# A change to a kernel

A Trainium2 kernel in Tile. Each change is traced through the code before it is run; then its result is given, and at the end why.

## The inputs

From the reference program:

~~~python
D_MODEL = 1024
BATCH = 1
SEQ = 1024
DEPTH = 1
MIX_W = D_MODEL // 2
NSA_HEAD_DIM = 64
NSA_HEADS = MIX_W // NSA_HEAD_DIM
NSA_KV_GROUPS = 2
NSA_HPG = NSA_HEADS // NSA_KV_GROUPS
NSA_KV_W = NSA_KV_GROUPS * NSA_HEAD_DIM
NSA_CMP_BLOCK = 32
NSA_CMP_STRIDE = 16
NSA_CMP_HIDDEN = 256
NSA_SEL_BLOCK = 64
NSA_N_SEL = 16
NSA_WINDOW = 512
Q_BLOCK = 128
NSA_IN = MIX_W + 6 * NSA_KV_W + 3 * NSA_HEADS
RWKV_HEAD_DIM = 64
RWKV_HEADS = MIX_W // RWKV_HEAD_DIM
RWKV_DECAY_RANK = 64
RWKV_AAA_RANK = 64
RWKV_GATE_RANK = 128
RWKV_VRES_RANK = 32
RWKV_LN_EPS = 64e-5
RWKV_IN = 3 * MIX_W + RWKV_DECAY_RANK + RWKV_AAA_RANK + RWKV_GATE_RANK
GDN_HEAD_DIM = 128
GDN_HEADS = MIX_W // GDN_HEAD_DIM
GDN_CONV = 4
GDN_CHUNK = 64
GDN_IN = 4 * MIX_W + 2 * GDN_HEADS
GATE_IN = 3 * D_MODEL
D_IN = NSA_IN + RWKV_IN + GDN_IN + GATE_IN
D_FF = 4 * D_MODEL
EPS = 1e-6
NEG = -1e30
FORCE = 1e4
kernel_name = 'hybrid_nsa_rwkv7_gdn_block'
_first_inputs = setup_inputs
~~~

The reference program's inputs, by name, type and shape:

~~~text
x: float32 [1, 1024, 1024]
norm_mix_g: float32 [1, 1024]
w_in: float32 [1, 1024, 8224]
nsa_q_norm: float32 [1, 64]
nsa_k_norm: float32 [1, 3, 64]
nsa_cmp_pos: float32 [1, 2, 32, 64]
nsa_cmp_w1: float32 [1, 2, 2048, 256]
nsa_cmp_w2: float32 [1, 2, 256, 64]
rwkv_mu: float32 [1, 1792]
rwkv_w0: float32 [1, 512]
rwkv_w_up: float32 [1, 64, 512]
rwkv_a0: float32 [1, 512]
rwkv_a_up: float32 [1, 64, 512]
rwkv_g_up: float32 [1, 128, 512]
rwkv_k_k: float32 [1, 512]
rwkv_k_a: float32 [1, 512]
rwkv_r_k: float32 [1, 512]
rwkv_ln_w: float32 [1, 512]
rwkv_ln_b: float32 [1, 512]
rwkv_v0: float32 [0, 512]
rwkv_vres_down: float32 [0, 1024, 32]
rwkv_vres_up: float32 [0, 32, 512]
gdn_conv_w: float32 [1, 4, 1536]
gdn_a_log: float32 [1, 4]
gdn_dt_bias: float32 [1, 4]
gdn_norm_w: float32 [1, 128]
w_branch: float32 [1, 3, 512, 1024]
w_out: float32 [1, 1024, 1024]
norm_ffn_g: float32 [1, 1024]
w_ff1: float32 [1, 1024, 4096]
w_ff2: float32 [1, 4096, 1024]
~~~

## The kernel

This version passes the check below. Parts that the changes do not touch are left out, as marked.

~~~python
import math
from collections import deque
from contextlib import ExitStack
import concourse.bass as bass
import concourse.tile as tile
from concourse import mybir
from concourse.masks import make_identity
from concourse._compat import with_exitstack
F32 = mybir.dt.float32
F32R = mybir.dt.float32r
BF16 = mybir.dt.bfloat16
AF = mybir.ActivationFunctionType
OP = mybir.AluOpType
# ... lines 14 to 16 left out
P = 128
S = 1024
D = 1024
# ... lines 20 to 71 left out
        self.tc, self.nc, self.time = tc, tc.nc, 0.0
        self.last = self.anchor = None
        self.dense = False
    def matmul(self, out, lhsT, rhs, **kw):
        m, n = lhsT.free_size(), out.free_size()
        if lhsT.dtype == F32:
            self.time += (2 * n + 64 if m <= 64 else 4 * max(n, P)) / 2400
        else:
            self.time += max(n, 64) / 2400
        return self.note(self.nc.tensor.matmul(out, lhsT=lhsT, rhs=rhs, **kw))
    def transpose(self, out, x, ident):
        self.time += (0.04 if x.free_size() <= 64 else 0.109)
        return self.note(self.nc.tensor.transpose(out, x, ident))
# ... lines 85 to 91 left out
class Block:
    def __init__(self, ctx, tc, a, out):
        self.ctx, self.tc, self.nc, self.a, self.out = ctx, tc, tc.nc, a, out
        self.te = Tensor(tc)
        self.jobs, self.waiting, self.tasks = [], deque(), []
# ... lines 97 to 106 left out
    def tl(self, tag, bufs, shape=None, dt=F32, name=None):
        return self.wk.tile(shape or [P, 512], dt, name=name or tag, tag=tag, bufs=bufs)
    def mps(self, tag="m", bufs=2):
        return self.psm.tile([P, 512], F32, name="mps", tag=tag, bufs=bufs)
    def task(self, gen, order, when=None):
        t = Task(gen, order, when)
        self.tasks.append(t)
        return t
# ... lines 115 to 118 left out
    def dense_step(self):
        if self.current is None:
# ... lines 121 to 123 left out
            elif len(self.waiting) > self.keep:
                j = Task(self.fill(*self.waiting.popleft()), 0)
# ... lines 126 to 128 left out
        at = self.tc.cur_priority
        self.tc.cur_priority = at + self.delta
        self.te.dense, self.te.anchor = True, self.te.last
        self.current.step(lambda: self.te.time)
        self.te.dense = False
# ... lines 134 to 137 left out
    def run(self, until):
        now = lambda: self.te.time
        while not until():
            if self.owed > 0.64 and self.dense_step():
                self.owed -= 0.64
                continue
            can = [t for t in self.tasks if t.when is None or t.when()]
            due = [t for t in can if t.ready <= now()]
            if due:
                t = min(due, key=lambda t: t.order)
                at = now()
                self.te.fresh = None
                t.step(now)
                self.te.last = self.te.fresh or self.te.last
                self.owed = min(self.owed + self.share * (now() - at), 2.0)
                if t.done:
                    self.tasks.remove(t)
            elif self.dense_step():
                self.owed = max(self.owed - 0.64, 0.0)
            else:
                assert can, "no task can go on"
                self.te.time = min(t.ready for t in can)
# ... lines 160 to 162 left out
    def constants(self):
        nc, c, a = self.nc, self.const, self.a
        self.ident = c.tile([P, P], F32, name="ident")
# ... lines 166 to 175 left out
        at = 0
# ... lines 177 to 191 left out
        ps = self.mps("d")
# ... lines 193 to 206 left out
        raw = pool.tile([P, kt, cols], F32, name="wraw", tag="wraw", bufs=raws)
        nc.sync.dma_start(out=raw, in_=src.rearrange("(k p) c -> p k c", p=P))
        hi = pool.tile([P, kt, cols], F32R, name="whi", tag="whi", bufs=bufs)
# ... lines 210 to 220 left out
    def mm3_steps(self, ps, w, m, rhs, n, kt, k0=0, kts=None):
# ... lines 222 to 229 left out
    def norm_T(self, xs, gain, hi, lo, pool, psum, bufs):
        nc = self.nc
        xn = []
        for x in xs:
            sq = pool.tile([P, D], F32, name="nsq", tag="nsq", bufs=bufs)
# ... lines 235 to 251 left out
        for half in range(2):
# ... lines 253 to 261 left out
        ps = {half: self.psf.tile([P, 512], F32, name="fps") for half in halves}
# ... lines 263 to 314 left out
    def flip(self, ps, x, n=4):
# ... lines 316 to 367 left out
        for half in range(2):
            nc.scalar.activation(out=wa[half][0:64], in_=wa[half][0:64], func=AF.Tanh)
            nc.scalar.activation(out=gd[half], in_=gd[half], func=AF.Sigmoid)
        self.mark = mark = [0] * 8 + [9, 9, 9]
# ... lines 372 to 398 left out
    def _rwkv_unit(self, u, jobs, rkv, wa, gd, consts, shared):
        nc, col, a = self.nc, self.col, self.a
        pp, q = u // 4, u % 4
        hf, t0 = q // 2, q % 2 * 256
        mark = self.mark
# ... lines 404 to 423 left out
        tt, ts, stt = nc.vector.tensor_tensor, nc.vector.tensor_scalar, nc.vector.scalar_tensor_tensor
# ... lines 425 to 454 left out
        sq = ta("sq")
# ... lines 456 to 462 left out
        for x in range(2):
            ts(out=pr(k2)[:, x], in0=pr(av)[:, x], scalar1=1.0, scalar2=one("rwkv_k_a", x), op0=OP.subtract, op1=OP.mult)
        stt(out=pr(k2), in0=pr(k2), scalar=1.0, in1=k, op0=OP.add, op1=OP.mult)
# ... lines 466 to 469 left out
        for x, t in enumerate((k2, kk)):
            for h in range(2):
                tt(out=BK[HH[h], :, :, 1 - (x ^ h)], in0=ch2(t)[HH[h]], in1=ch2(WI)[HH[h]], op=OP.mult)
        mark[u] = 1
        yield LAT[1]
        yield lambda: mark[u - 1] >= 3
        ps = ps_tile()
        for i in range(4):
            two = slice(i * P, i * P + P)
            self.te.matmul(ps[:, 2 * i:2 * i + 2], lhsT=sq[:, two], rhs=sums[:, 4], start=True, stop=True)
# ... lines 480 to 485 left out
        ts(out=n2[:, 0:8], in0=n2[:, 0:8], scalar1=EPS, scalar2=None, op0=OP.add)
# ... lines 487 to 490 left out
        for i in range(2):
            m = lambda y, n: gmask[n, y, None, None, :].to_broadcast([n.stop - n.start, 2, 2, 64])
            for h in range(2):
# ... lines 494 to 502 left out
                tt(out=G[i][:, :, :, h], in0=pv[:, :, :, 1], in1=m(0, slice(0, P)), op=OP.mult)
                yield LAT[2]
        nc.gpsimd.tensor_tensor(out=LTc, in0=LTc, in1=n2[:, 0:8, None].to_broadcast([P, 8, 64]), op=OP.mult)
# ... lines 506 to 510 left out
        KB, VS = (self.tl(n, KVBUF, [P, 2, 4, 2, 64]) for n in ("KB", "VS"))
        for e in range(2):
            pv = self.flip(ps_tile(), lambda c: BK[:, e, c].rearrange("p x t -> p (x t)"))
            nc.scalar.copy(KB[:, e], pv)
            yield LAT[4]
        pv = self.flip(ps_tile(), lambda i: v[:, i // 2, t0 + i % 2 * P:t0 + i % 2 * P + P])
        for h in range(2):
            for c in range(2):
                copy = nc.scalar.copy if h else nc.vector.tensor_copy
                copy(VS[HH[1 - h], :, c::2, h], pv[HH[c], :, h].rearrange("p (e i) j -> p e i j", e=2))
        yield LAT[4]
        mark[u] = 2
        yield lambda: mark[u - 1] >= 3
# ... lines 524 to 526 left out
        nc.gpsimd.tensor_tensor(out=ch(L16), in0=LTc, in1=m16[:, None, :].to_broadcast([P, 8, 64]), op=OP.mult)
        def mm8(lhs, rhs, tag):
            ps = ps_tile(tag, 1)
            for c in range(8):
                x = slice(c * 64, c * 64 + 64)
                for h in HH:
                    self.te.matmul(ps[h, x], lhsT=lhs[h, x], rhs=rhs[h, x], start=True, stop=True)
            return ps
        mark[u] = 2.5
        yield LAT[12]
        ps = mm8(L16, T16, "i")
        X = L16
        nc.scalar.copy(X, ps)
        yield LAT[6]
        ps = mm8(U16, X, "i")
        tt(out=T16, in0=ps, in1=T16, op=OP.add)
        T32 = T16
        yield LAT[6]
        yield lambda: mark[u - 2] >= 5
        U64 = self.tl("U64", 2)
        pv = self.flip(ps_tile("i", 1), lambda i: T32[:, i * P:(i + 1) * P])
        for h in range(2):
            for c in range(2):
                copy = nc.scalar.copy if h else nc.vector.tensor_copy
                copy(ch(U64)[HH[h], c::2], pv[HH[c], :, h])
        X32 = wk.tile([P, 8, 32], F32, name="X32", tag="X32", bufs=1)
        UC, TC = ch(U64), ch(T32)
        ps = ps_tile("i", 1).rearrange("p (c t) -> p c t", t=32)
# ... lines 555 to 557 left out
        nc.scalar.copy(X32[32:64], ps[32:64, 0:8])
        nc.vector.tensor_copy(X32[96:P], ps[96:P, 0:8])
        yield LAT[6]
        ps = ps_tile("i", 1).rearrange("p (c t) -> p c t", t=32)
# ... lines 562 to 564 left out
        nc.scalar.copy(UC[0:32, :, 32:64], ps[0:32, 0:8])
        nc.vector.tensor_copy(UC[64:96, :, 32:64], ps[64:96, 0:8])
        mark[u] = 3
        yield lambda: mark[u - 1] >= 5
# ... lines 569 to 572 left out
        for c in range(4):
            g, ag = (t[c // 2][:, :, c % 2] for t in (G, AG))
            kb, vs = KB[:, :, c], VS[:, :, c]
            if c == 2:
                yield lambda: mark[u - 1] >= 6
                vb = self.tl("vb", 1)
                for h in range(2):
                    o = HH[1 - h]
                    bonus = n2[o, 8:16].rearrange("p (x c) -> p x c", x=2)[:, :, :, None]
                    nc.gpsimd.tensor_tensor(out=ch2(vb)[HH[h]], in0=VS[o, :, :, h], in1=bonus.to_broadcast([64, 2, 4, 64]), op=OP.mult)
                mark[u] = 4
# ... lines 584 to 592 left out
            for h in range(2):
                o = HH[h]
                nc.gpsimd.tensor_tensor(out=Zw[o], in0=vs[o, :, h], in1=wcx[o, :, c, None].to_broadcast([64, 2, 64]), op=OP.mult)
# ... lines 596 to 605 left out
            for h in range(2):
                o = HH[h]
                tt(out=vs[o, :, h], in0=pv[o, 1], in1=n2x[o, :, c, None].to_broadcast([64, 2, 64]), op=OP.mult)
            yield LAT[9]
            for x, h, o in heads:
                self.te.matmul(pv[o, 2, x], lhsT=kb[:, x, h], rhs=vs[:, x, h], start=True, stop=True)
            if c < 3:
                for x, h, o in heads:
                    stt(out=VS[o, x, c + 1, h], in0=pv[o, 2, x], scalar=wcx[o, x, c:c + 1], in1=Zw[o, x], op0=OP.mult, op1=OP.add)
            else:
                Z = wk.tile([P, 2, 64], F32, name="Z0", tag="Z0", bufs=3)
                for x in range(2):
                    stt(out=Z[:, x], in0=pv[:, 2, x], scalar=wcx[:, x, c:c + 1], in1=Zw[:, x], op0=OP.mult, op1=OP.add)
# ... lines 619 to 623 left out
        nc.scalar.copy(Y, psy)
        mark[u] = 5
# ... lines 626 to 629 left out
        nc.vector.tensor_reduce(out=st[:, 0], in_=Yc, axis=AX, op=OP.add)
        ts(out=st[:, 0], in0=st[:, 0], scalar1=1.0 / 64, scalar2=None, op0=OP.mult)
        bc = lambda ap: ap[:, :, None].to_broadcast([P, 8, 64])
        bl = lambda i: ln[:, i, :, None, :].to_broadcast([P, 2, 4, 64])
        tt(out=Yc, in0=Yc, in1=bc(st[:, 0]), op=OP.subtract)
        y2 = t3("yg")
        nc.scalar.activation(out=y2, in_=Y, func=AF.Square)
        nc.vector.tensor_reduce(out=st[:, 1], in_=ch(y2), axis=AX, op=OP.add)
        nc.scalar.activation(out=st[:, 2], in_=st[:, 1], func=AF.Sqrt, scale=1.0 / 64, bias=self.epsln)
        nc.vector.reciprocal(st[:, 2], st[:, 2])
        tt(out=Yc, in0=Yc, in1=bc(st[:, 2]), op=OP.mult)
        tt(out=ch2(Y), in0=ch2(Y), in1=bl(0), op=OP.mult)
        nc.gpsimd.tensor_tensor(out=ch2(Y), in0=ch2(Y), in1=bl(1), op=OP.add)
        nc.gpsimd.tensor_tensor(out=Y, in0=Y, in1=vb, op=OP.add)
        ps = ps_tile("o", 1)
# ... lines 645 to 647 left out
        nc.scalar.copy(gg, ps)
# ... lines 649 to 654 left out
        nc.sync.dma_start(out=self.o_spill["b"][2 * pp:2 * pp + 2, :, q * 256:q * 256 + 256].rearrange("x p t -> p x t"), in_=pr(gg))
        mark[u] = 6
    def small_cols(self):
# ... lines 658 to 667 left out
        for half in range(2):
            ps = self.mps("d")
            n = slice(half * 512, half * 512 + 512)
# ... lines 671 to 674 left out
            nc.scalar.copy(ab[:, n], ps[:64])
        ps = self.mps("d").rearrange("p (s y c) -> p s y c", y=2, c=32)
        for st in range(NST):
            self.te.transpose(ps[:, st].rearrange("p y c -> p (y c)"), ab[:, st * P:(st + 1) * P], self.ident[:64, :64])
        for t, c in ((gates, slice(0, 24)), (self.gab, slice(24, 32))):
            nc.vector.tensor_copy(t, ps[:, :, 0, c])
            nc.vector.tensor_tensor(out=t, in0=ps[:, :, 1, c], in1=t, op=OP.add)
# ... lines 682 to 703 left out
    def gdn_small(self):
        nc, a, c1 = self.nc, self.a, self.const
        tt, ts, stt = nc.vector.tensor_tensor, nc.vector.tensor_scalar, nc.vector.scalar_tensor_tensor
# ... lines 707 to 710 left out
        tl = lambda name: c1.tile([P, 8, 4], F32, name=name)
        x, e, z, z2, p = (self.tl(n, 1, [P, 8, 4]) for n in ("g_x", "g_e", "g_z", "g_z2", "g_p"))
        bc = lambda ap: ap[:, None, :].to_broadcast([P, 8, 4])
        tt(out=x, in0=self.gab[:, :, 0:4], in1=bc(hc[:, 1]), op=OP.add)
        ts(out=e, in0=x, scalar1=-1.0, scalar2=None, op0=OP.mult)
        tt(out=e, in0=x, in1=e, op=OP.max)
        nc.scalar.activation(out=e, in_=e, func=AF.Exp, scale=-1.0)
        ts(out=z, in0=e, scalar1=2.0, scalar2=None, op0=OP.add)
        nc.vector.reciprocal(z, z)
        tt(out=z, in0=z, in1=e, op=OP.mult)
        tt(out=z2, in0=z, in1=z, op=OP.mult)
        ts(out=p, in0=z2, scalar1=1.0 / 19, scalar2=None, op0=OP.mult)
        for k in range(8, 0, -1):
            stt(out=p, in0=p, scalar=1.0 / (2 * k + 1), in1=z2, op0=OP.add, op1=OP.mult)
        stt(out=p, in0=p, scalar=1.0, in1=z, op0=OP.add, op1=OP.mult)
        ts(out=x, in0=x, scalar1=0.0, scalar2=None, op0=OP.max)
        stt(out=x, in0=p, scalar=2.0, in1=x, op0=OP.mult, op1=OP.add)
# ... lines 728 to 732 left out
    def gdn_decay(self):
        nc, c1, g = self.nc, self.wk, self.g_g
        tt = nc.vector.tensor_tensor
        tl = lambda name: c1.tile([P, 8, 4], F32, name=name)
        ps = self.mps()
# ... lines 738 to 745 left out
        tt(out=self.ekl, in0=self.gam[:, 1], in1=self.gam[:, 0], op=OP.subtract)
        ps = self.mps()
        self.te.transpose(ps[:32, :P], self.gam[:, 0].rearrange("p s h -> p (s h)"), self.ident)
# ... lines 749 to 753 left out
    def gdn(self):
# ... lines 755 to 761 left out
        tt, ts, stt = nc.vector.tensor_tensor, nc.vector.tensor_scalar, nc.vector.scalar_tensor_tensor
        def raw_tile(ct):
            raw = self.tl("graw", 2, [P, S + 3])
            nc.gpsimd.memset(raw[:, 0:3], 0.0)
            def take(ps, half):
                nc.scalar.copy(raw[:, 3 + half * 512:515 + half * 512], ps)
            yield from self.proj_T(GD0 + ct * P, take)
            return raw
        def conv(ct, out):
            raw = yield from raw_tile(ct)
            acc = self.tl("gacc", 2, [P, S])
            ts(out=acc, in0=raw[:, 0:S], scalar1=cw[:, ct:ct + 1], scalar2=None, op0=OP.mult)
            for t in range(1, 4):
                stt(out=acc, in0=raw[:, t:t + S], scalar=cw[:, t * 12 + ct:t * 12 + ct + 1], in1=acc, op0=OP.mult, op1=OP.add)
            nc.scalar.activation(out=out, in_=acc.rearrange("p (s t) -> p s t", t=P), func=AF.Silu)
        self.mark = mark = [0] * 8 + [9, 9, 9]
        kqs = {}
        def key(h):
            kqs[h] = self.tl("KQ", 2, [P, NST, 2, P])
            yield from conv(4 + h, kqs[h][:, :, 0, :])
        def value(h):
            vn = self.tl("gv", 2, [P, S])
            yield from conv(8 + h, vn.rearrange("p (s t) -> p s t", t=P))
            return vn
        def gate(h):
            zr = yield from raw_tile(12 + h)
# ... lines 788 to 791 left out
        for h in range(4):
            free = lambda h=h: h < 2 or mark[2 * h - 3] >= 6
            jobs.append([self.job(key(h), free), self.job((lambda h: (yield from conv(h, kqs[h][:, :, 1, :])))(h), free),
                         self.job(value(h), free), self.job(gate(h), free)])
        shared = {}
        units = [self.task(self._gdn_unit(u, jobs[u // 2], kqs, shared), u,
                           lambda u=u: mark[u - 1] >= 2 and mark[u - 3] >= 5) for u in range(8)]
        self.finish(*units)
    def _gdn_norms(self, h, KQ):
        nc = self.nc
        tt, ts = nc.vector.tensor_tensor, nc.vector.tensor_scalar
        ps = self.mps()
        sq = self.tl("gacc", 2, [P, S], name="gsq")
        nc.scalar.activation(out=sq.rearrange("p (s t) -> p s t", t=P), in_=KQ[:, :, 1, :], func=AF.Square)
        for st in range(NST):
            self.te.matmul(ps[:, st:st + 1], lhsT=sq[:, st * P:(st + 1) * P], rhs=self.ones[:, 0:1], start=True, stop=True)
# ... lines 808 to 811 left out
        ts(out=nq, in0=nq, scalar1=float(P) ** -0.5, scalar2=None, op0=OP.mult)
        ts(out=neg, in0=self.eg[:, 0, :, h], scalar1=-1.0, scalar2=None, op0=OP.mult)
        tt(out=egnq, in0=self.eg[:, 0, :, h], in1=nq, op=OP.mult)
# ... lines 815 to 817 left out
    def _gdn_unit(self, u, jobs, kqs, shared):
        nc, mark = self.nc, self.mark
        h, hf = u // 2, u % 2
        tt, ts, stt = nc.vector.tensor_tensor, nc.vector.tensor_scalar, nc.vector.scalar_tensor_tensor
        mps, wk = self.mps, self.wk
# ... lines 823 to 833 left out
        s4 = slice(hf * 4, hf * 4 + 4)
        bc4 = lambda ap: ap[:, :, None].to_broadcast([P, 4, P])
        Dm = self.tl("gD", 2)
        for i, st in enumerate(S4):
            stt(out=Dm[:, i * P:(i + 1) * P], in0=row[:, i * P:(i + 1) * P], scalar=self.gam[:, 0, st, h:h + 1], in1=self.triN,
                op0=OP.subtract, op1=OP.min)
        nc.scalar.activation(out=Dm, in_=Dm, func=AF.Exp)
        Ds = self.tl("gDs", 2)
        nc.gpsimd.tensor_tensor(out=r4(Ds), in0=r4(Dm), in1=self.triS[:, None, :].to_broadcast([P, 4, P]), op=OP.mult)
# ... lines 843 to 847 left out
        for j in range(2):
            ps = mps()
# ... lines 850 to 854 left out
            tt(out=dg, in0=pv[:, :, 0], in1=self.ident[:, None, :].to_broadcast([P, 2, P]), op=OP.mult)
            j2 = slice(2 * j, 2 * j + 2)
            nc.vector.tensor_reduce(out=n2[:, j2], in_=dg, axis=AX, op=OP.add)
            ts(out=n2[:, j2], in0=n2[:, j2], scalar1=EPS, scalar2=None, op0=OP.add)
            nc.vector.reciprocal(bn2[:, j2], n2[:, j2])
            tt(out=bn2[:, j2], in0=bn2[:, j2], in1=self.beta[:, hf * 4 + 2 * j:hf * 4 + 2 * j + 2, h], op=OP.mult)
            ts(out=nbn2[:, j2], in0=bn2[:, j2], scalar1=-1.0, scalar2=None, op0=OP.mult)
            for e in range(2):
                x = slice((2 * j + e) * P, (2 * j + e + 1) * P)
                stt(out=LT[:, x], in0=pv[:, e, 0], scalar=nbn2[:, 2 * j + e:2 * j + e + 1], in1=Ds[:, x], op0=OP.mult, op1=OP.mult)
            y = slice(2 * j * P, (2 * j + 2) * P)
# ... lines 866 to 873 left out
        for dst, src, sc in ((Vn, lambda st: vn[:, st * P:(st + 1) * P], inv_n),
                             (Kg, lambda st: KQ[:, st, 0, :], self.ekl[:, s4, h])):
            ps = mps()
            for i, st in enumerate(S4):
                self.te.transpose(ps[:, i * P:(i + 1) * P], src(st), self.ident)
            tt(out=r4(dst), in0=r4(ps), in1=bc4(sc), op=OP.mult)
            yield GLAT[4]
        mark[u] = 2
        def mm4(lhs, rhs):
            ps = mps("i", 1)
            for i in range(4):
                x = slice(i * P, (i + 1) * P)
                if rhs is None:
                    self.te.transpose(ps[:, x], lhs[:, x], self.ident)
                else:
                    self.te.matmul(ps[:, x], lhsT=lhs[:, x], rhs=rhs[:, x], start=True, stop=True)
            return ps
        yield lambda: mark[u - 1] >= 3
        X = self.tl("gX", 1)
        nc.gpsimd.tensor_tensor(out=r4(X), in0=r4(LT), in1=self.gm[:, None, :].to_broadcast([P, 4, P]), op=OP.mult)
        yield GLAT[5]
        nc.scalar.copy(X, mm4(X, T))
        yield GLAT[6]
        tt(out=T, in0=mm4(U, X), in1=T, op=OP.add)
        yield GLAT[6]
        nc.scalar.copy(U, mm4(T, None))
        L4, T4, U4 = r4(LT), r4(T), r4(U)
        x4 = lambda n: wk.tile([P, 4, n], F32, name="gXb", tag=f"gX{n}", bufs=1)
        i4 = lambda n: mps("i", 1).rearrange("p (x t) -> p x t", t=n)
        X, ps = x4(32), i4(32)
# ... lines 904 to 907 left out
        nc.scalar.copy(X[32:64], ps[32:64, 0:4])
        nc.vector.tensor_copy(X[96:P], ps[96:P, 0:4])
        yield GLAT[6]
        ps = i4(32)
        for i in range(4):
            for j in (0, 64):
                d = slice(j + 32, j + 64)
# ... lines 915 to 917 left out
        nc.scalar.copy(U4[0:32, :, 32:64], ps[0:32, 0:4])
        nc.vector.tensor_copy(U4[64:96, :, 96:P], ps[64:96, 0:4])
        yield GLAT[6]
        X, ps = x4(64), i4(64)
        for i in range(4):
            self.te.matmul(ps[64:P, i], lhsT=L4[0:64, i, 64:P], rhs=T4[0:64, i, 0:64], start=True, stop=True)
        nc.scalar.copy(X[64:P], ps[64:P, 0:4])
        yield GLAT[6]
        ps = i4(64)
        for i in range(4):
            self.te.matmul(ps[0:64, i], lhsT=X[64:P, i], rhs=U4[64:P, i, 64:P], start=True, stop=True)
        nc.scalar.copy(U4[0:64, :, 64:P], ps[0:64, 0:4])
        mark[u] = 3
        yield lambda: mark[u - 1] >= 5 and mark[u - 2] >= 6
# ... lines 932 to 934 left out
        for i, st in enumerate(S4):
            x = slice(i * P, (i + 1) * P)
            ps = mps("c", 1)
            self.te.matmul(ps[:, 0:P], lhsT=KQ[:, st, 0, :], rhs=Z, start=True, stop=True)
            xh = wk.tile([P, P], F32, name="gxh", tag="gxh", bufs=2)
            stt(out=xh, in0=ps[:, 0:P], scalar=neg[:, st:st + 1], in1=Vn[:, x], op0=OP.mult, op1=OP.add)
# ... lines 941 to 943 left out
            ts(out=yb, in0=ps[:, P:2 * P], scalar1=bn2[:, i:i + 1], scalar2=None, op0=OP.mult)
# ... lines 945 to 947 left out
            stt(out=Zn, in0=Z, scalar=self.eg[:, 1, st, h:h + 1], in1=ps[:, 2 * P:3 * P], op0=OP.mult, op1=OP.add)
            py = mps("y", 1)
# ... lines 950 to 953 left out
            stt(out=O[:, x], in0=py[:, P:2 * P], scalar=nq[:, st:st + 1], in1=a1, op0=OP.mult, op1=OP.add)
            Z = Zn
            yield GLAT[8]
        mark[u] = 5
        shared[h][-1] = Z
        sq = self.tl("go2", 1)
        nc.scalar.activation(out=sq, in_=O, func=AF.Square)
        st_ = wk.tile([P, 2, 4], F32, name="gs2", tag="gs2", bufs=2)
        nc.vector.tensor_reduce(out=st_[:, 0], in_=r4(sq), axis=AX, op=OP.add)
        nc.scalar.activation(out=st_[:, 1], in_=st_[:, 0], func=AF.Sqrt, scale=1.0 / P, bias=self.eps)
        nc.vector.reciprocal(st_[:, 1], st_[:, 1])
        tt(out=r4(O), in0=r4(O), in1=bc4(st_[:, 1]), op=OP.mult)
        yield GLAT[9]
        yield lambda: jobs[3].done and mark[u - 1] >= 6
        zs = jobs[3].result
        ps = mps("o", 1)
        for i in range(4):
            self.te.transpose(ps[:, i * P:(i + 1) * P], O[:, i * P:(i + 1) * P], self.ident)
        oc = self.tl("go2", 1, name="goc")
        T_ = slice(hf * 512, hf * 512 + 512)
        stt(out=oc, in0=ps, scalar=self.col["gdn_norm_w"][:, 0:1], in1=zs[:, T_], op0=OP.mult, op1=OP.mult)
        nc.sync.dma_start(out=self.o_spill["c"][h, :, T_], in_=oc)
        mark[u] = 6
    def nsa_consts(self):
        nc, a, c1 = self.nc, self.a, self.const
        self.identb = self.tl("identb", 1, [P, P], BF16)
        nc.gpsimd.tensor_copy(self.identb, self.ident)
# ... lines 981 to 999 left out
        self.qg = self.tl("qg", 1, [P, 1])
        nc.gpsimd.tensor_scalar(out=self.qg, in0=self.col["nsa_q_norm"], scalar1=SC, scalar2=None, op0=OP.mult)
        self.kg = self.tl("kg", 1, [P, 3, 64])
        nc.gpsimd.dma_start(out=self.kg, in_=a["nsa_k_norm"][0].partition_broadcast(P))
    def head_rms(self, x, n, g, gain, outs, sq, tag):
        nc = self.nc
        tt = nc.vector.tensor_tensor
        st = self.wk.tile([P, g], F32, name="hst", tag="hst" + tag, bufs=1)
        nc.scalar.activation(out=sq, in_=x, func=AF.Square)
        nc.vector.tensor_reduce(out=st[:n], in_=sq, axis=AX, op=OP.add)
        nc.scalar.activation(out=st[:n], in_=st[:n], func=AF.Sqrt, scale=1.0 / 64, bias=self.eps[:n])
        nc.vector.reciprocal(st[:n], st[:n])
        tt(out=sq, in0=x, in1=st[:n, :, None].to_broadcast([n, g, 64]), op=OP.mult)
        for o in outs:
            tt(out=o, in0=sq, in1=gain[:n, None, :].to_broadcast([n, g, 64]), op=OP.mult)
    def nsa(self):
        tc = self.tc
        self.run(lambda: len(self.waiting) < 3 * KT and self.current is None)
# ... lines 1018 to 1024 stand in the diff
        with tc.tile_pool(name="nsap", bufs=1, reuse_waits="tile") as wk:
            self.wk = wk
            prep = [self.task(self._nsa_kv(br, half, K2, V2), br * 2 + half)
                    for br, (K2, V2) in enumerate(((K2s, V2s), (K2w, V2w))) for half in range(2)]
            prep.append(self.task(self._nsa_compress(K2c, V2c), 4))
            self.finish(*prep)
        with tc.tile_pool(name="nsaw", bufs=1, reuse_waits="tile") as wk:
            self.wk = wk
            self._nsa_attn(K2s, K2w, V2s, V2w, K2c, V2c)
        self.wk = outer
    def norm64(self, x, gain, tag, out=None):
        nc = self.nc
        sq = self.tl(tag + "sq", 1)
        nc.scalar.activation(out=sq, in_=x, func=AF.Square)
        ps = self.mps("pt", 2)
        for i in range(4):
            self.te.matmul(ps[:, 2 * i:2 * i + 2], lhsT=sq[:, i * P:(i + 1) * P], rhs=self.blk64, start=True, stop=True)
# ... lines 1042 to 1048 stand in the diff
        for i in range(4):
            self.te.matmul(ps[:, i * P:(i + 1) * P], lhsT=rb[:, i * P:(i + 1) * P], rhs=self.ident, start=True, stop=True)
        o = x if out is None else ps
        nc.vector.scalar_tensor_tensor(out=o, in0=x, scalar=gain, in1=ps, op0=OP.mult, op1=OP.mult)
        return o
    def _nsa_kv(self, br, half, K2, V2):
        nc = self.nc
        n = slice(half * 512, half * 512 + 512)
        kr = self.tl("kr", 4)
        nc.sync.dma_start(out=kr, in_=self.nsa_in[6 + 2 * br, :, n])
        vr = self.tl("vr", 4)
        nc.sync.dma_start(out=vr, in_=self.nsa_in[7 + 2 * br, :, n])
        yield NLAT[1]
        k = yield from self.norm64(kr, self.col["nsa_k_norm"][:, 1 + br:2 + br], "k", PSUM)
        for g in range(2):
            nc.scalar.copy(K2[0:64, g, n], k[g * 64:g * 64 + 64])
            nc.vector.tensor_tensor(out=K2[64:128, g, n], in0=k[g * 64:g * 64 + 64], in1=K2[0:64, g, n].bitcast(F32), op=OP.subtract)
        ps = self.mps("pt", 2)
        for i in range(4):
            self.te.transpose(ps[:, i * P:(i + 1) * P], vr[:, i * P:(i + 1) * P], self.ident)
        s = slice(4 * half, 4 * half + 4)
        pv = ps.rearrange("p (s g d) -> p s g d", s=4, g=2)
        nc.scalar.copy(V2[:, s, :, 0:64], pv)
        nc.vector.tensor_tensor(out=V2[:, s, :, 64:128], in0=pv, in1=V2[:, s, :, 0:64].bitcast(F32), op=OP.subtract)
    def _nsa_compress(self, K2c, V2c):
        nc, a = self.nc, self.a
        tt, ts = nc.vector.tensor_tensor, nc.vector.tensor_scalar
        pr = self.tl("posr", 1, [64, 64])
        nc.gpsimd.dma_start(out=pr, in_=a["nsa_cmp_pos"][0].rearrange("j l d -> (j l) d"))
        pos2 = self.tl("pos2", 1, [P, 2, 16])
        ps = self.mps("pt", 2)
        self.te.transpose(ps[:64, :64], pr, self.ident[:64, :64])
# ... lines 1081 to 1087 stand in the diff
            nc.sync.dma_start(out=kT[0:64], in_=src)
            nc.sync.dma_start(out=kT[64:128, :, 0:S - 16], in_=src[:, :, 16:S])
            w1 = self.tl("cw1", 1, [P, 16, 256])
            w1v = a["nsa_cmp_w1"][0, x].rearrange("(l d) c -> d l c", d=64)
            for q in range(2):
                nc.sync.dma_start(out=w1[0:64, q * 8:q * 8 + 8], in_=w1v[:, q * 8:q * 8 + 8])
                nc.sync.dma_start(out=w1[64:128, q * 8:q * 8 + 8], in_=w1v[:, 16 + q * 8:24 + q * 8])
            w2 = self.tl("cw2", 2, [P, 2, 64])
            nc.sync.dma_start(out=w2, in_=a["nsa_cmp_w2"][0, x].rearrange("(k p) c -> p k c", p=P))
            yield NLAT[2]
            hp = self.mps("o", 1)
            for l in range(16):
                xl = self.tl("xl", 3, [P, 2, 63])
                (nc.vector if l % 2 else nc.gpsimd).tensor_scalar(
                    out=xl, in0=kT[:, :, l:l + 16 * 62 + 1:16], scalar1=pos2[:, x, l:l + 1], scalar2=None, op0=OP.add)
                self.te.matmul(hp[:126, :256], lhsT=xl.rearrange("p g c -> p (g c)"), rhs=w1[:, l, :], start=(l == 0), stop=(l == 15))
                yield NLAT[3]
            hid = self.tl("hid", 1, [126, 256])
            nc.scalar.activation(out=hid, in_=hp[:126, :256], func=AF.Silu)
            yield NLAT[4]
            ps = self.mps("pt", 2)
            for t in range(2):
                self.te.transpose(ps[:, t * 126:t * 126 + 126], hid[:, t * P:(t + 1) * P], self.ident[:126, :126])
# ... lines 1111 to 1113 left out
            ps = self.mps("pt", 2)
# ... lines 1115 to 1119 left out
            if x == 0:
                kn = self.tl("kn", 1, [64, 2, 64])
                sq = self.tl("knq", 1, [64, 2, 64])
                nc.vector.memset(kn, 0.0)
                nc.vector.tensor_copy(kn[:63], pv)
                self.head_rms(kn[:63], 63, 2, self.kg[:, 0], [kn[:63]], sq[:63], "c")
                yield NLAT[4]
                ps = self.mps("pt", 2)
                self.te.transpose(ps[:, 0:64], kn.rearrange("p g d -> p (g d)"), self.ident[:64, :64])
                for g in range(2):
                    src = ps[g * 64:g * 64 + 64, 0:64]
                    nc.scalar.copy(K2c[0:64, g], src)
                    tt(out=K2c[64:128, g], in0=src, in1=K2c[0:64, g].bitcast(F32), op=OP.subtract)
            else:
# ... lines 1134 to 1184 stand in the diff
        for lo in range(0, L, 512):
            n = min(512, L - lo)
            m = [(n - P, self.mtri)] if lo + n == L else []
            segs[1].append((lo, K2s[:, g, lo:lo + n], n, m))
        for lo in range(W0, W1, 512):
            n = min(512, W1 - lo)
            m = [(n - P, self.mtri)] if lo + n == W1 else []
            if lo == W0 and qb >= 4:
                m = m + [(0, self.mtail)]
            segs[2].append((1024 + lo - W0, K2w[:, g, lo:lo + n], n, m))
        segs[0].append((1664, K2c[:, g, :], 64, [(0, self.mcmp[:, qb])]))
        st = self.wk.tile([P, 5, 3], F32, name="ast", tag="ast", bufs=4)
        mx, sm, mx2, sm2 = st[:, 0], st[:, 1], st[:, 2], st[:, 3]
        for b, pieces in enumerate(segs):
# ... lines 1199 to 1206 stand in the diff
                nc.vector.tensor_reduce(out=(mx if i == 0 else mx2)[:, b:b + 1], in_=ps[:, :n], axis=AX, op=OP.max, negate=True)
                tiles.append(ps)
            if len(pieces) == 2:
                tt(out=mx[:, b:b + 1], in0=mx[:, b:b + 1], in1=mx2[:, b:b + 1], op=OP.min)
            for i, (c, keys, n, masks) in enumerate(pieces):
                nc.scalar.activation(out=Pt[:, c:c + n], in_=tiles[i][:, :n], func=AF.Exp, bias=mx[:, b:b + 1],
                                     accum_out=(sm if i == 0 else sm2)[:, b:b + 1])
            if len(pieces) == 2:
                tt(out=sm[:, b:b + 1], in0=sm[:, b:b + 1], in1=sm2[:, b:b + 1], op=OP.add)
            yield NLAT[7]
        r = st[:, 4]
        nc.vector.reciprocal(r, sm)
        tt(out=r, in0=r, in1=self.gs[:, qb, H * 3 + 0:H * 3 + 3], op=OP.mult)
        if qb == 0:
            tt(out=r[:, 0:1], in0=r[:, 0:1], in1=self.rowok, op=OP.mult)
        for b in range(3):
            c = segs[b][0][0]
            n = sum(x[2] for x in segs[b])
# ... lines 1225 to 1273 stand in the diff
        T = slice(hf * 512, hf * 512 + 512)
        tt, stt = nc.vector.tensor_tensor, nc.vector.scalar_tensor_tensor
        pool = lambda name: tc.tile_pool(name=name, bufs=1, reuse_waits="tile", side=("right", "left")[hf])
        div = lambda: TDIV[hf] if self.tasks else TDIV[1]
        def load(src, kt, cols):
            return self.load_w(src, kt, cols, wp, wbufs, TRAW[hf], div())
        with pool("tacc") as ap, pool("tw") as wp:
            acc = ap.tile([P, 4, D], F32, name="acc")
            for st in range(4):
                nc.sync.dma_start(out=acc[:, st], in_=a["x"][0, T.start + st * P:T.start + (st + 1) * P, :])
            def accum(lhs, w_rows, k0, c0):
                ws = [load(w_rows[(k0 + j) * P:(k0 + j + 2) * P, c0:c0 + 512], 2, 512) for j in (0, 2)]
                for st in range(4):
                    m = slice(st * P, (st + 1) * P)
                    ps = psum()
                    for k in range(4):
                        (wh, wl), j = ws[k // 2], k % 2
                        self.te.matmul(ps, lhsT=lhs[0](k0 + k)[:, m], rhs=wh[:, j, :], start=(k == 0), stop=False)
                        self.te.matmul(ps, lhsT=lhs[0](k0 + k)[:, m], rhs=wl[:, j, :], start=False, stop=False)
                        self.te.matmul(ps, lhsT=lhs[1](k0 + k)[:, m], rhs=wh[:, j, :], start=False, stop=(k == 3))
                        yield
                    tt(out=acc[:, st, c0:c0 + 512], in0=ps, in1=acc[:, st, c0:c0 + 512], op=OP.add)
            with pool("tm") as mp:
                mt = lambda n, dt=F32R, bufs=KT: mp.tile([P, 512], dt, name=n, tag="m" + n[-1], bufs=bufs)
                mh, ml, m = [], [], [mt("ms", F32, KT + 1) for _ in range(KT)]
                with pool("to") as op:
                    for b in range(3):
                        oh, ol = [], []
                        for k in range(4):
                            raw = op.tile([P, 512], F32, name="or", tag="gin", bufs=3)
                            nc.sync.dma_start(out=raw, in_=self.o_spill["abc"[b]][k, :, T])
# ... lines 1305 to 1307 left out
                            oh.append(hi)
                            ol.append(lo)
                        for dt in range(KT):
# ... lines 1311 to 1320 left out
                            stt(out=g if b else m[dt], in0=g, scalar=1.0, in1=ps, op0=OP.add, op1=OP.mult)
                            if b:
                                nc.gpsimd.tensor_tensor(out=m[dt], in0=m[dt], in1=g, op=OP.add)
                            if b == 2:
                                mh.append(mt("mh"))
                                ml.append(mt("ms", F32R, KT + 1))
                                nc.scalar.activation(out=mh[dt], in_=m[dt], func=AF.Copy, scale=0.5)
                                stt(out=ml[dt], in0=m[dt], scalar=0.5, in1=mh[dt].bitcast(F32), op0=OP.mult, op1=OP.subtract)
                lhs = tuple((lambda k, t=t: t[k]) for t in (mh, ml))
                for c0 in range(0, D, 512):
                    for k0 in range(0, KT, 4):
                        yield from accum(lhs, a["w_out"][0], k0, c0)
            with pool("th") as hp:
                h2 = tuple(hp.tile([P, KT, 512], F32R, name=n) for n in ("h2h", "h2l"))
# ... lines 1335 to 1337 left out
                with pool("tf") as fp:
                    G = 4
                    def up(ft):
# ... lines 1341 to 1354 left out
                        fs.append(self.split(hi, lo, r, FSPLIT))
                    fs, n = [], DFF // P
                    for g in range(0, n, G):
                        for ft in range(g and g + 1, min(g + G + 1, n)):
                            yield from up(ft)
                        now, fs = fs[:G], fs[G:]
                        lhs = (lambda k: now[k][0], lambda k: now[k][1])
                        for c0 in range(0, D, 512):
                            yield from accum(lhs, a["w_ff2"][0][g * P:(g + G) * P, :], 0, c0)
# ... lines 1364 to 1367 left out
    def scratch(self):
# ... lines 1369 to 1372 left out
        for C in (64, 128):
            self.inv_dram[C] = []
            for i in range(2):
# ... lines 1376 to 1381 left out
                self.inv_dram[C].append(ds)
    def build(self):
# ... lines 1384 to 1388 left out
        self.o_spill = {}
        for b in "abc":
            self.o_spill[b] = self.dram.tile([4, P, S], F32, name="o_" + b)
        self.gates = self.dram.tile([3 * KT, P, S], F32, name="gates")
        self.nsa_in = self.dram.tile([10, P, S], F32, name="nsa_in")
# ... lines 1394 to 1397 left out
        self.fpool = right("fpool")
# ... lines 1399 to 1405 left out
        self.waiting.extend((t * P, self.nsa_in[t]) for t in range(10))
# ... lines 1407 to 1434 left out
def kernel(**inputs):
    import numpy as _np
    import concourse.bacc as _bacc
    from concourse.bass_utils import run_bass_kernel_spmd as _run
# ... lines 1439 to 1449 left out
~~~

## The check

Each version is built for the chip and then run in the instruction-level simulator with its race detector on. The run must end, and the outputs must be finite and agree with the reference within bounds. A version can fail by a data race, a semaphore race, a deadlock, NaN or inf, wrong values, a read of memory that it has not written, or a refusal by the build. The simulator fills memory that was never written with NaN and refuses most reads of bytes that still belong to an earlier tile. Tile gives a tile its slot at its first write; tiles of one tag take their slots in the order in which the code first writes them, while other ready work may be reordered; a deadlock over slots is found when the kernel is built.

## Change 1, to the kernel above

~~~diff
--- before.py
+++ after.py
@@ -1018,7 +1018,7 @@
         K2s, K2w = (self.tl(n, 1, [P, 2, S], F32R) for n in ("K2s", "K2w"))
         V2s, V2w = (self.tl(n, 1, [P, NST, 2, P], F32R) for n in ("V2s", "V2w"))
         K2c = self.tl("K2c", 1, [P, 2, 64], F32R)
-        V2c = self.tl("V2c", 1, [64, 2, P], F32R)
+        V2c = self.tl("V2c", 1, [P, 2, P], F32R)
         self.nsa_consts()
         self.share, self.delta, self.keep = NBESIDE
         outer = self.wk
@@ -1042,7 +1042,7 @@
         r = self.tl("r64", 2, [P, 8])
         nc.scalar.activation(out=r, in_=ps[:, 0:8], func=AF.Sqrt, bias=self.eps)
         nc.vector.reciprocal(r, r)
-        rb = self.tl(tag + "rb", 1)
+        rb = self.tl(tag + "sq", 1, name="qrb")
         nc.gpsimd.tensor_copy(rb.rearrange("p (x d) -> p x d", d=64), r[:, :, None].to_broadcast([P, 8, 64]))
         yield NLAT[0]
         ps = self.mps("pt", 2)
@@ -1081,7 +1081,7 @@
         pv = ps[:64, :64].rearrange("d (j l) -> d j l", j=2)
         nc.vector.tensor_copy(pos2[0:64], pv[:, :, 0:16])
         nc.vector.tensor_copy(pos2[64:128], pv[:, :, 16:32])
-        ts(out=V2c, in0=self.ident[:64, None, :].to_broadcast([64, 2, P]), scalar1=0.0, scalar2=None, op0=OP.mult)
+        ts(out=V2c, in0=self.ident[:, None, :].to_broadcast([P, 2, P]), scalar1=0.0, scalar2=None, op0=OP.mult)
         for x in range(2):
             kT = self.tl("kT", 1, [P, 2, S])
             src = self.nsa_in[4 + x].rearrange("(g d) s -> d g s", g=2)
@@ -1134,51 +1134,53 @@
                 nc.scalar.copy(V2c[:63, :, 0:64], pv)
                 tt(out=V2c[:63, :, 64:128], in0=pv, in1=V2c[:63, :, 0:64].bitcast(F32), op=OP.subtract)
     def _nsa_attn(self, K2s, K2w, V2s, V2w, K2c, V2c):
-        self.mark = mark = [0] * 32 + [9, 9]
+        self.mark = mark = [0] * 16 + [9, 9]
         qs = {}
         def query(i):
-            half, hp = i // 4, i % 4
+            half, g, j = i // 4, i // 2 % 2, i % 2
             nc = self.nc
-            q = self.tl("q", 1)
-            nc.sync.dma_start(out=q, in_=self.nsa_in[hp, :, half * 512:half * 512 + 512])
+            q = self.tl("q", 1, [P, 2, 256])
+            t0 = half * 512 + j * 256
+            nc.sync.dma_start(out=q, in_=self.nsa_in[2 * g:2 * g + 2, :, t0:t0 + 256].rearrange("x p t -> p x t"))
             yield NLAT[5]
-            QH = self.tl("QH", 2, [P, 2, 512], F32R)
-            QL = self.tl("QL", 2, [P, 2, 512], F32R)
-            q = yield from self.norm64(q, self.qg, "q")
+            QH = self.tl("QH", 2, [P, 2, 2, 256], F32R)
+            QL = self.tl("QL", 2, [P, 2, 2, 256], F32R)
+            yield from self.norm64(q.rearrange("p x t -> p (x t)"), self.qg, "q")
             for e in range(2):
                 h = slice(e * 64, e * 64 + 64)
                 for x in (e, 1 - e):
-                    nc.scalar.copy(QH[x * 64:x * 64 + 64, e], q[h])
-                    nc.gpsimd.tensor_tensor(out=QL[x * 64:x * 64 + 64, e], in0=q[h], in1=QH[h, e].bitcast(F32), op=OP.subtract)
+                    o = slice(x * 64, x * 64 + 64)
+                    nc.scalar.copy(QH[o, :, e], q[h])
+                    nc.gpsimd.tensor_tensor(out=QL[o, :, e], in0=q[h], in1=QH[h, :, e].bitcast(F32), op=OP.subtract)
             yield NLAT[6]
             qs[i] = QH, QL
         units = []
-        for u in range(32):
-            if u % 4 == 0:
-                i = u // 4
-                self.task(query(i), u - 5, lambda i=i: i == 0 or ((i - 1) in qs and mark[4 * i - 5] >= 2))
+        for u in range(16):
+            if u % 2 == 0:
+                i = u // 2
+                self.task(query(i), u - 2, lambda i=i: i == 0 or ((i - 1) in qs and mark[2 * i - 3] >= 1))
             units.append(self.task(self._nsa_unit(u, qs, (K2s, K2w, K2c), (V2s, V2w, V2c)), u,
-                                   lambda u=u: u // 4 in qs and mark[u - 1] >= 1 and mark[u - 2] >= 2))
-        self.run(lambda: mark[15] >= 2)
+                                   lambda u=u: u // 2 in qs and mark[u - 1] >= 2))
+        self.run(lambda: mark[7] >= 2)
         self.end_mixed()
         self.finish(*units)
     def _nsa_unit(self, u, qs, K, V):
-        half, hp, qb = u // 16, u // 4 % 4, u // 16 * 4 + u % 4
-        g = hp // 2
-        QH, QL = qs[u // 4]
+        g, qb = u // 4 % 2, u // 8 * 4 + u % 4
+        t = slice(u % 2 * P, u % 2 * P + P)
+        QH, QL = qs[u // 2]
         Ps = []
-        for e in range(2):
-            Ps.append((yield from self._nsa_head(qb, g, 2 * hp + e, QH[:, e], QL[:, e], *K)))
+        for h in range(4):
+            lhs = (Q[:, h // 2, h % 2, t] for Q in (QH, QL))
+            Ps.append((yield from self._nsa_head(qb, g, 4 * g + h, *lhs, *K)))
         self.mark[u] = 1
-        yield lambda: self.mark[u - 1] >= 2
         yield NLAT[8]
-        yield from self._nsa_pv(qb, g, hp, Ps, *V)
+        yield from self._nsa_pv(qb, g, Ps, *V)
         self.mark[u] = 2
     def _nsa_head(self, qb, g, H, QH, QL, K2s, K2w, K2c):
         nc = self.nc
         tt, ts = nc.vector.tensor_tensor, nc.vector.tensor_scalar
-        qs = slice(qb % 4 * P, qb % 4 * P + P)
-        Pt = self.tl("P", 4, [P, 1728])
+        Pt = self.tl("P", 4, [P, 1792])
+        nc.gpsimd.memset(Pt[:, 1728:1792], 0.0)
         k0 = max(0, qb - 4)
         L, W0, W1 = (qb + 1) * P, k0 * P, (qb + 1) * P
         segs = [[], [], []]
@@ -1199,8 +1201,8 @@
             tiles = []
             for i, (c, keys, n, masks) in enumerate(pieces):
                 ps = self.mps("s", 3)
-                self.te.matmul(ps[:, :n], lhsT=QH[:, qs], rhs=keys, start=True, stop=False)
-                self.te.matmul(ps[:, :n], lhsT=QL[:, qs], rhs=keys, start=False, stop=not masks)
+                self.te.matmul(ps[:, :n], lhsT=QH, rhs=keys, start=True, stop=False)
+                self.te.matmul(ps[:, :n], lhsT=QL, rhs=keys, start=False, stop=not masks)
                 for j, (mo, m) in enumerate(masks):
                     w = m.shape[-1]
                     self.te.matmul(ps[:, mo:mo + w], lhsT=self.identb, rhs=m, start=False, stop=(j == len(masks) - 1))
@@ -1225,49 +1227,40 @@
             eng = nc.gpsimd if b in POOLB else nc.vector
             eng.tensor_scalar(out=Pt[:, c:c + n], in0=Pt[:, c:c + n], scalar1=r[:, b:b + 1], scalar2=None, op0=OP.mult)
         return Pt
-    def _nsa_pv(self, qb, g, hp, Ps, V2s, V2w, V2c):
+    def _nsa_pv(self, qb, g, Ps, V2s, V2w, V2c):
         nc = self.nc
         tt = nc.vector.tensor_tensor
         k0 = max(0, qb - 4)
-        blocks = [(kb * P, P, V2s[:, kb, g, :]) for kb in range(qb + 1)]
-        blocks += [(1024 + (kb - k0) * P, P, V2w[:, kb, g, :]) for kb in range(k0, qb + 1)]
-        blocks += [(1664, 64, V2c[:, g, :])]
-        po = self.mps("o", 1)[:, 0:256]
+        blocks = [(kb * P, V2s[:, kb, g, :]) for kb in range(qb + 1)]
+        blocks += [(1024 + (kb - k0) * P, V2w[:, kb, g, :]) for kb in range(k0, qb + 1)]
+        blocks += [(1664, V2c[:, g, :])]
+        po = self.mps("o", 1)
         last = len(blocks) - 1
-        todo = []
-        for b0 in range(0, len(blocks), 2):
-            bl = blocks[b0:b0 + 2]
+        todo = deque()
+        def product():
+            i, v, PH, PL = todo.popleft()
+            self.te.matmul(po, lhsT=v, rhs=PH, start=(i == 0), stop=False)
+            self.te.matmul(po, lhsT=v, rhs=PL, start=False, stop=(i == last))
+        for i, (c, v) in enumerate(blocks):
             ps = self.mps("pt", 2)
-            for j, (c, n, v) in enumerate(bl):
-                for e in range(2):
-                    self.te.transpose(ps[:n, (j * 2 + e) * P:(j * 2 + e + 1) * P], Ps[e][:, c:c + n], self.ident)
+            for h in range(4):
+                self.te.transpose(ps[:, h * P:(h + 1) * P], Ps[h][:, c:c + P], self.ident)
             PH = self.tl("PH", 3, [P, 512], F32R)
             PL = self.tl("PL", 3, [P, 512], F32R)
-            runs = []
-            for j, (c, n, v) in enumerate(bl):
-                if runs and runs[-1][2] == n:
-                    runs[-1][1] = (j + 1) * 256
-                else:
-                    runs.append([j * 256, (j + 1) * 256, n])
-            for x0, x1, n in runs:
-                nc.scalar.copy(PH[:n, x0:x1], ps[:n, x0:x1])
-                tt(out=PL[:n, x0:x1], in0=ps[:n, x0:x1], in1=PH[:n, x0:x1].bitcast(F32), op=OP.subtract)
-            todo.append((b0, bl, PH, PL))
+            nc.scalar.copy(PH, ps)
+            tt(out=PL, in0=ps, in1=PH.bitcast(F32), op=OP.subtract)
+            todo.append((i, v, PH, PL))
             if len(todo) == 2:
-                self._pv_mm(po, *todo.pop(0), last)
+                product()
             yield NLAT[9]
-        self._pv_mm(po, *todo.pop(0), last)
-        tmp = self.tl("otmp", 1, [64, 256])
+        product()
+        tmp = self.tl("otmp", 1, [64, 512])
         nc.scalar.copy(tmp, po[64:128])
-        oT = self.tl("oT", 2, [P, P])
+        oT = self.tl("oT", 1, [P, 2, P])
+        h4 = lambda ap: ap.rearrange("p (x e t) -> p x e t", x=2, e=2)
         for e in range(2):
-            tt(out=oT[e * 64:e * 64 + 64], in0=po[0:64, e * P:(e + 1) * P], in1=tmp[:, e * P:(e + 1) * P], op=OP.add)
-        nc.sync.dma_start(out=self.o_spill["a"][hp, :, qb * P:(qb + 1) * P], in_=oT)
-    def _pv_mm(self, po, b0, blocks, PH, PL, last):
-        for j, (c, n, v) in enumerate(blocks):
-            x = slice(j * 256, (j + 1) * 256)
-            self.te.matmul(po, lhsT=v, rhs=PH[:n, x], start=(b0 + j == 0), stop=False)
-            self.te.matmul(po, lhsT=v, rhs=PL[:n, x], start=False, stop=(b0 + j == last))
+            tt(out=oT[e * 64:e * 64 + 64], in0=h4(po[0:64])[:, :, e], in1=h4(tmp)[:, :, e], op=OP.add)
+        nc.sync.dma_start(out=self.o_spill["a"][2 * g:2 * g + 2, :, qb * P:(qb + 1) * P].rearrange("x p t -> p x t"), in_=oT)
     def tail(self, hf, wbufs):
         nc, a, tc = self.nc, self.a, self.tc
         psum = lambda: (self.pst or self.psf).tile([P, 512], F32, name="fps")
~~~

### Trace

1. Hunks in the diff's order.
- `nsa`: V2c grows from 64 to P partitions; bytes per partition are unchanged.
- `norm64`: `rb` leaves its own tag `krb`/`qrb` and takes tag `tag + "sq"`, bufs 1, the tag of `sq`.
- `_nsa_compress`: the zeroing of V2c covers P partitions.
- `_nsa_attn`: 16 units instead of 32. A query covers two head pairs by 256 tokens, tiles `q`, `QH`, `QL` are reshaped, and gates and mark indices change.
- `_nsa_unit`/`_nsa_head`: four heads per unit; `P` tile of 1792 columns with a GpSimd memset of the last 64; `lhsT=QH` is already sliced.
- `_nsa_pv`: one 128-row block per step, four heads wide; `po` is 512 columns; `otmp` and `oT` are reshaped; `_pv_mm` is gone.

2. V2c. `ts(out=V2c, in0=self.ident[:, None, :].to_broadcast([P, 2, P]), ...)` writes all 128 partitions before `V2c[:63, ...]` is overwritten. Rows 63 to 127 hold 0. The operands have 128 partitions on both sides. Closed.

3. `norm64` for tag `"q"`. In one step with no yield: `sq` is written, four matmuls read it into a `"pt"` bank, `r` is formed, and `rb` is written. `rb` takes the slot after those matmuls, which `r` needs anyway. Then `yield NLAT[0]`, and four matmuls read `rb` into a second `"pt"` bank. Can the next query enter meanwhile? Its gate needs `(i - 1) in qs`, which is set after `norm64` returns. Closed for queries.

4. `norm64` for tag `"k"`. Four `_nsa_kv` tasks live in `prep` together, and nothing gates one on another: `self.task(self._nsa_kv(...), br * 2 + half)` has no `when`. Each loads `kr`, `vr` (4 slots each) and yields `NLAT[1]`. No TensorE time is charged in that step, so the four become due at nearly the same time. Call them A, B, C, D.
- A's step traces sqA, four matmuls into ptA1, rA and rbA, then yields `NLAT[0]`. The matmul charge is 4 x 4 x 128 / 2400 = 0.85 us.
- If `NLAT[0]` exceeds 0.85 us plus any dense work put in between, A is not due and B, the lowest order among the due, steps. B traces sqB, its matmuls into ptB1, and rbB. C and D may follow before A is due.
- Only after B's step does A trace ptA2, the matmuls that read rbA.

The value of `NLAT[0]` is left out. It stands for a wait over a Square, the matmuls, a Sqrt, a reciprocal and a GpSimd copy of 512 columns. Per the Trainium skill's ScalarE page, one 512-column ACTIVATE with pointer bias alone takes about 280 + 0.833 x 512 = 706 ns, so a value below 0.85 would not cover the chain. Dense work between could add something: `owed` is capped at 2.0.

5. Does that order close a cycle with the new tag? The order of first writes in tag `"ksq"` is sqA, rbA, sqB, rbB, ..., one slot. In tag `"pt"`, two slots, it is ptA1, ptB1, ..., ptA2.
- sqB needs the slot of rbA, free only after the matmuls that read rbA and write ptA2.
- ptA2's first write must come after ptB1's, since tiles of one tag are first written in code order.
- ptB1's first write is `self.te.matmul(ps[:, 2 * i:2 * i + 2], lhsT=sq[...])`, which reads sqB.

So sqB waits on ptA2, ptA2 on ptB1, and ptB1 on sqB. More `"pt"` slots being free does not help, as the order inside the tag binds.

6. Was the same trace order sound before? There sqB took the `"ksq"` slot as soon as ptA1's matmuls ended. ptB1 and ptC1 could be written; ptC1 is drained into rC, which takes rA's slot in `r64` after rbA is written. ptA2 then takes ptC1's bank, the rbA matmuls run, and rbB gets the `krb` slot. The separate tag is thus what let B's statistics go ahead of A's second product. The change removes it for `"k"` as well, though its name `"qrb"` speaks only of queries.

7. Attention indices. u = 0: i = 0, half 0, g 0, j 0, qb 0, t = 0:128. u = 7: i = 3, half 0, g 1, j 1, qb 3, t = 128:256, tokens 256 + 128 = 384, which is qb 3. u = 15: i = 7, half 1, g 1, qb 7, t0 = 768 plus 128 = 896. Head 4g + h matches pair 2g + h // 2, e = h % 2. The generator `lhs` is unpacked in the same call, so `h` is current.

8. Gates. `mark[2 * i - 3]` is mark[-1] = 9 for i = 1; for i = 2 it is mark[1], the last unit that uses qs[0], past its scores. `QH`, two slots, is therefore freed by work already traced. Unit u waits for mark[u - 1] >= 2, so four `P` slots serve one unit at a time. mark[7] >= 2 means units 0 to 7, all of tokens 0 to 511. Closed.

9. Query split. `nc.scalar.copy(QH[o, :, e], q[h])` moves [64, 2, 256] on both sides. QL subtracts `QH[h, :, e]`, written first in the pass x = e. Both SBUF inputs start at the same partition h. Closed.

10. `P` and PV. Columns 1728:1792 are set to 0 by `nc.gpsimd.memset`, and 1664:1728 come from the compressed branch. Block (1664, V2c) transposes 128 written columns; the extra rows are 0 against V2c's 0. The shortest case, qb = 0, has 3 blocks, with the product one block behind and a final `product()`; start at i = 0, stop at i = 2. `po` is 512 fp32, one 2 KiB bank, one group, as the skill's PSUM page allows. PH/PL hold at most 2 live of 3 slots.

11. Output. `h4(po[0:64])[:, :, e]` is [64, 2, 128]; `tmp` matches and only one input is PSUM. The store puts oT[:, x] at head pair 2g + x. Closed. Space: `P` +1 KiB, `otmp` +1 KiB, `qrb` -2 KiB, `oT` level. No net growth.

12. Weighing. The attention rewrite holds in values, bounds and space. The one fault found is the slot cycle of step 5 in the `_nsa_kv` phase, certain if two of the four tasks interleave at `yield NLAT[0]`, which the 0.85 us charge and the four-deep `kr`/`vr` tags make likely. The hidden `NLAT[0]` is the remaining doubt. The forecast is a deadlock found while building.

Verdict before the run: it deadlocks (chance of passing: 35 in 100).

### Result

The version deadlocked.

~~~text
DeadlockException: Deadlock detected!
Tile ksq_10020 (needed by I-10021, InstActivation from kernel.py::1038) is waiting for a slot of tag 'ksq' (without tag= or offset=, a tile's tag is its name) of pool 'nsap' (bufs=1); all of that tag's slots are held by qrb_10015.
Tile whi_10170 (needed by I-10172, InstTensorCopy from kernel.py::214) is waiting for a slot of tag 'whi' (without tag= or offset=, a tile's tag is its name) of pool 'fpool' (bufs=2); all of that tag's slots are held by whi_10057, whi_9986.
Tile wraw_10285 (needed by I-10286, InstDMACopy from kernel.py::208) is waiting for a slot of tag 'wraw' (without tag= or offset=, a tile's tag is its name) of pool 'fpool' (bufs=2); all of that tag's slots are held by wraw_10168, wraw_10223.
Tile hid_10504 (needed by I-10505, InstActivation from kernel.py::1106) is waiting for a slot of tag 'hid' (without tag= or offset=, a tile's tag is its name) of pool 'nsap' (bufs=1); all of that tag's slots are held by hid_10294.
If the tiles on a line above must be live at the same time, raise bufs= for their tag or give some of them another tag.
  line 1439, in kernel: with tile.TileContext(nc, schedule_with_timeline_sim=True) as tc:
~~~

## Trying a fix

Step 5 found it: ksq_10020, the next task's sq written at line 1038, waits for the one ksq slot that qrb_10015 holds. The repair is to give tag "k" a separate rb slot again; "q" may keep sharing, since the query gates let only one norm64 run.

~~~diff
--- before.py
+++ after.py
@@ -1043,5 +1043,5 @@
         nc.scalar.activation(out=r, in_=ps[:, 0:8], func=AF.Sqrt, bias=self.eps)
         nc.vector.reciprocal(r, r)
-        rb = self.tl(tag + "sq", 1, name="qrb")
+        rb = self.tl("krb" if tag == "k" else "qsq", 1, name=tag + "rb")
         nc.gpsimd.tensor_copy(rb.rearrange("p (x d) -> p x d", d=64), r[:, :, None].to_broadcast([P, 8, 64]))
         yield NLAT[0]
~~~

The four _nsa_kv tasks get the order of tags that the passing kernel had, so a later task's sq no longer waits for rb. Pool nsap regains 2 KiB per partition for krb, as before the change. Pool nsaw keeps the saving that pays for P and otmp. The risk is a fault in the attention rewrite hidden behind this deadlock; steps 7 to 11 found its indices, gates and bounds sound, so a pass is likely. Chance of passing: 86 in 100.

The patched version passed the check.

The pass confirms that giving tag "k" a separate rb slot again ends the deadlock, and that queries may share theirs; the patched version was not run on a chip. The patch cures the fault. It takes up 2 KiB per partition again in pool nsap, for `krb`. Neither rewritten attention nor the shared "q" slot was tested alone. No other place to mend shows.

## Why change 1 failed

The rule that decides the case is the check's own: tiles of one tag are first written in code order. A shared one-slot tag is therefore sound only if the last readers of each tile can run without waiting, directly or through the order of another tag, for the first write of a later tile of that tag. In the first kernel `self.tl(tag + "rb", 1)` protected this. For tag `"q"` the gate `(i - 1) in qs` does so. The `"pt"` leg, which no message names, is likely.

On a chip. The build stops while the instructions are being ordered, so no program exists and nothing reaches a chip.

The trace in hindsight. The forecast was right, and by the cause that the message reports. Steps 4 to 6 decided it: four ungated tasks, the yield between `rb` and its readers, and the cycle through `ksq` and `pt`.

One figure in step 4 does not fit its use: 706 ns is the Trainium skill's ScalarE cost with a pointer bias, and the 512-column Square in `norm64` is given no bias. With immediate scale and bias the page gives 186 + 0.833 x 512, about 612 ns. The chain still exceeds 0.85 us once the matmuls are added. That threshold also rests on when `Task.step` reads the clock, which is left out: if it reads it after the step, B can go ahead at a smaller `NLAT[0]` too.

`NLAT[0]` is left out as well, so the interleaving was an estimate. The result bears it out: if the numbers run in traced order, the gap from 10015 to 10020 has no room for the copy into `rb`, the next `"pt"` tile and its four matmuls.

The pass of the patched version agrees with step 3, that queries do not overlap in the shared tag, and with steps 7 to 11 as far as the build and the simulator check them.

To carry over. When a tile is moved into another tile's one-slot tag inside a generator, check for every caller whether a second instance can start at a yield while the moved tile is still unread, and whether its readers write a tag whose first writes are ordered behind that instance.
